# A change to a kernel

A Trainium2 kernel in Tile for eight cores. Each change is traced through the code before it is run; then its result is given, and at the end why.

## The inputs

From the reference program:

~~~python
D_MODEL = 1024
BATCH = 1
SEQ = 256
DEPTH = 2
D_MIX = D_MODEL
CONV_CH = D_MIX // 2
SGU_CH = D_MIX - CONV_CH
CONV_GROUPS = 8
SGU_HEADS = 4
SGU_HEAD_DIM = SGU_CH // SGU_HEADS
CONV_WIDTH = 31
CHUNK = 128
D_IN = 2 * CONV_CH + 2 * SGU_CH
D_FF = 2816
N_EXPERTS = 8
TOP_K = 2
N_DENSE = (DEPTH + 1) // 2
N_MOE = DEPTH // 2
EPS = 1e-6
DEPTH_2 = 1
N_META = 16
BLOCK = 128
PAD = BLOCK - N_META
HEAD_DIM = 64
SB_HEADS = 8
SB_WIDTH = SB_HEADS * HEAD_DIM
SWA_Q_HEADS = 16
SWA_KV_HEADS = 2
SWA_GROUP = SWA_Q_HEADS // SWA_KV_HEADS
SWA_WIDTH = SWA_Q_HEADS * HEAD_DIM
SWA_KV_WIDTH = SWA_KV_HEADS * HEAD_DIM
WINDOW = 128
ROPE_THETA = 10000.0
RMS_EPS = 1e-6
SPLITS = (SB_WIDTH, SB_WIDTH, SB_WIDTH, SWA_WIDTH, SWA_KV_WIDTH, SWA_KV_WIDTH, SB_WIDTH, SWA_WIDTH, D_MODEL, D_MODEL)
IN_COLS = sum(SPLITS)
_drawn_inputs = setup_float32
def setup_float32(seed=0):
    out = dict(first_inputs(seed))
    for name, value in second_inputs(seed + 1).items():
        if name != "x":
            out[name + "_2"] = value
    return out
def setup_float32(seed=0):
    import zlib
    import numpy as np
    out = dict(_drawn_inputs(seed))
    spreads = {}
    factors = {'conv_nb': 3.478,
     'sgu_nb': 3.863,
     'norm_gain_2': 7.977,
     'attn_sinks_2': 8.0,
     'final_norm_gain_2': 2.707}
    for name, (base, spread) in spreads.items():
        noise = np.random.default_rng([zlib.crc32(name.encode()), seed]).standard_normal(out[name].shape)
        drawn = base * np.exp(spread * noise) if base else spread * noise
        out[name] = __import__('jax').numpy.asarray(drawn.astype(out[name].dtype))
    for name, factor in factors.items():
        out[name] = (out[name] * factor).astype(out[name].dtype)
    return out
def setup_inputs():
    return {k: jnp.asarray(v).astype(jnp.bfloat16) for k, v in setup_float32(0).items()}
~~~

## The kernel

This version passes the check below. Parts that the changes do not touch are left out, as marked.

~~~python
import ml_dtypes
import numpy as np
from concourse import mybir
import concourse.bass as bass
BF = mybir.dt.bfloat16
F16 = mybir.dt.float16
F32 = mybir.dt.float32
I32 = mybir.dt.int32
ALU = mybir.AluOpType
AF = mybir.ActivationFunctionType
AX = mybir.AxisListType
EPS = 1e-6
NC8 = ("core_a", "core_b", "hbm")
def input_shard_spec():
    a = NC8
    return {
        "conv_w": (None, None, None, a),
        "conv_b": (None, a),
        "conv_ng": (None, a),
        "conv_nb": (None, a),
        "sgu_ng": (None, a),
        "sgu_nb": (None, a),
# ... lines 23 to 40 left out
def _tables():
    inv = 10000.0 ** (-np.arange(32, dtype=np.float32) / 32)
    pos = np.arange(272, dtype=np.float32)
    ang = inv[:, None] * pos[None, :]
    c, s = np.cos(ang), np.sin(ang)
    cs = np.concatenate([c, c, -s, s], 0)
    i = np.arange(128)
    ident = np.eye(128, dtype=np.float32)
    ustrict = (i[:, None] < i[None, :]).astype(np.float32)
    uincl = (i[:, None] <= i[None, :]).astype(np.float32)
    NEG = -1e30
    sbm = np.where((127 - i)[None, :] >= i[:, None], NEG, 0)
    m = np.arange(16)
    sw0 = np.zeros((128, 144), np.float32)
    sw0[:, :16] = np.where(i[:, None] < 112 + m[None, :], 0, NEG)
    sw0[:, 16:] = np.where(i[None, :] <= i[:, None], 0, NEG)
    sw1 = np.zeros((128, 256), np.float32)
    sw1[:, :128] = np.where(i[None, :] > i[:, None], 0, NEG)
    sw1[:, 128:] = np.where(i[None, :] <= i[:, None], 0, NEG)
    qc = np.concatenate([c, c, c, c], 0)[:, 16:]
    qs = np.concatenate([-s, s, -s, s], 0)[:, 16:]
    swap = ident[:, i ^ 32]
    f32 = np.concatenate([cs, qc, qs], 1).astype(np.float32)
    msk = np.concatenate([sbm, sw0, sw1], 1).astype(ml_dtypes.bfloat16)
    f16 = np.concatenate([ustrict, uincl, swap], 1).astype(np.float16)
    return f32, f16, msk
def kernel(tc, ins, outs):
    nc = tc.nc
    G8 = [list(range(8))]
    V, A, P, T, SY = nc.vector, nc.scalar, nc.gpsimd, nc.tensor, nc.sync
    ET = mybir.EngineType
    tf32, tf16, tmsk = _tables()
    cf32 = nc.inline_tensor(tf32, name="cf32")
    cf16 = nc.inline_tensor(tf16, name="cf16")
    cmsk = nc.inline_tensor(tmsk, name="cmsk")
    from contextlib import ExitStack
    es = ExitStack()
    with es:
        es.enter_context(tc.manual_schedule(engines={ET.SP, ET.Activation, ET.DVE, ET.PE, ET.Pool}))
        cst = es.enter_context(tc.sbuf_pool(name="cst", bufs=1))
        wp = es.enter_context(tc.sbuf_pool(name="wp", bufs=1))
        ap = es.enter_context(tc.sbuf_pool(name="ap", bufs=1))
        tp = es.enter_context(tc.sbuf_pool(name="tp", bufs=3))
        pp = es.enter_context(tc.psum_pool(name="pp", bufs=7))
        pw = es.enter_context(tc.psum_pool(name="pw", bufs=1))
        cnt = [0]
        def psum(shape, dt=F32):
            cnt[0] += 1
            n = 1
            for s in shape[1:]:
                n *= s
            full = pp.tile([128, 512 if dt == F32 else 1024], dt, name=f"ps{cnt[0]}", tag="ps")
            v = full[: shape[0], :n]
            if len(shape) == 3:
                v = v.rearrange("p (a b) -> p a b", a=shape[1])
            return v
        def tmp(shape, dt, tag, bufs=None):
            cnt[0] += 1
            n = 1
            for v_ in shape[1:]:
                n *= v_
            if dt == F32 and 192 <= n <= 280:
                full = tp.tile([128, 280], F32, name=f"{tag}_{cnt[0]}", tag="g", bufs=14)
                v = full[: shape[0], :n]
                return v.rearrange("p (a b) -> p a b", a=shape[1]) if len(shape) == 3 else v
            return tp.tile(list(shape), dt, name=f"{tag}_{cnt[0]}", tag=tag, **({"bufs": bufs} if bufs else {}))
        x_sb = ap.tile([128, 2, 1024], BF, name="x_sb", tag="big4", bufs=1)
        xin = ins["x"][0].rearrange("(s p) f -> p s f", p=128)
        SY.dma_start(out=x_sb[:, 0, :], in_=xin[:, 0, :])
        A.dma_start(out=x_sb[:, 1, :], in_=xin[:, 1, :])
        gmr = cst.tile([8, 128], BF, name="gmr")
        A.dma_start(out=gmr[:], in_=ins["norm_mix"][0].rearrange("(j p) -> j p", j=8))
        pid = SY.partition_id()
        vr = cst.tile([66, 128], BF, name="vr")
        sgw = cst.tile([128, 2, 128], BF, name="sgw")
        c16 = cst.tile([128, 384], F16, name="c16")
        ustr16, uinc16, swap16 = c16[:, 0:128], c16[:, 128:256], c16[:, 256:384]
        sng = cst.tile([128, 2, 64], BF, name="sng")
        snb = cst.tile([128, 2, 64], BF, name="snb")
        cb = cst.tile([1, 2, 64], BF, name="cb")
        sgb = cst.tile([1, 2, 128], BF, name="sgb")
        vr2 = cst.tile([5, 128], BF, name="vr2")
        ones16 = cst.tile([128, 128], F16, name="ones16")
        onesq = cst.tile([128, 128], BF, name="onesq")
        identbf = cst.tile([128, 128], BF, name="identbf")
        Cs = [ap.tile([128, 288], F16, name=f"C{l}") for l in range(2)]
        with tc.manual_schedule(engines={ET.Pool}):
            P.memset(onesq[:], 1.0)
            P.affine_select(out=identbf[:], in_=onesq[:], pattern=[[-1, 128]], base=0, channel_multiplier=1, compare_op=ALU.is_equal, fill=0.0)
            P.dma_start(out=vr[0:62, 0:64], in_=ins["conv_w"].rearrange("l t o c -> (l t o) c"))
            P.dma_start(out=vr[62:64, 0:64], in_=ins["conv_ng"][:, :])
            P.dma_start(out=vr[64:66, 0:64], in_=ins["conv_nb"][:, :])
            P.memset(ones16[:], 1.0)
            for l in range(2):
                P.memset(Cs[l][:, 0:32], 0.0)
# ... lines 136 to 140 left out
        queue, after = [], [None]
        def ld(out, in_):
            i = SY.dma_start(out=out, in_=in_)
            if after[0] is not None:
                tc.add_manual_dep(i.ins, after[0].ins.name, mybir.DependencyInfo(mybir.DependencyClass.Sync, mybir.DependencyReason.DATA), reason="loads wait for the exchange")
                after[0] = None
            return i
        def pump(n, gate=None):
            after[0] = gate
            for _ in range(n):
                if queue:
                    queue.pop(0)()
            after[0] = None
        def load_mixer(l):
            win_v = ins["w_in"][l].rearrange("(j p) f -> p j f", p=128) if l == 0 else ins["w_in"][l].rearrange("(p j) f -> p j f", j=8)
            w = wp.tile([128, 8, 320], BF, name=f"win{l}", tag=f"win{l}")
            for dst, src in (
# ... lines 158 to 165 left out
            o = wp.tile([128, 8, 128], BF, name=f"wout{l}")
# ... lines 167 to 174 left out
        xo = ap.tile([128, 2, 128], BF, name="xo")
# ... lines 176 to 180 left out
        fw = wp.tile([128, 8, 352], BF, name="fwg", tag="shA")
        fu = wp.tile([128, 8, 352], BF, name="fwu", tag="shB")
# ... lines 183 to 185 left out
        fd = wp.tile([128, 3, 1024], BF, name="fwd", tag="shC")
        for k in range(3):
            n = 128 if k < 2 else 96
            queue.append(lambda k=k, n=n: ld(fd[0:n, k, :], ins["ffn_wd"][0, 128 * k : 128 * k + n, :]))
        load_mixer(1)
        rt = cst.tile([128, 8], BF, name="rt")
        CS = cst.tile([128, 272], F32, name="CS")
        iota = cst.tile([128, 256], F16, name="iota")
        qcs = cst.tile([128, 512], F32, name="qcs")
        queue.append(lambda: ld(rt[:], ins["moe_router"][0]))
        mt = cst.tile([16, 1024], BF, name="mt")
        gn2 = cst.tile([128, 8], BF, name="gn2")
        snk = cst.tile([128, 2], BF, name="snk")
        fngb = cst.tile([128, 128], BF, name="fngb")
        msk = cst.tile([128, 528], BF, name="msk")
        sbm, sw0, sw1 = msk[:, 0:128], msk[:, 128:272], msk[:, 272:528]
        def load_expert(c):
            c0 = 256 * c
            w = wp.tile([128, 3, 2048], BF, name=f"mw{cnt[0]}_{c}", tag="mw", bufs=6)
            cnt[0] += 1
            wg = w[:, 0, :].rearrange("p (j f) -> p j f", j=8)
            wu = w[:, 1, :].rearrange("p (j f) -> p j f", j=8)
# ... lines 208 to 211 left out
            for k in range(2):
                queue.append(lambda k=k: ld(wd[:, k, :], ins["moe_wd"][0, 0, c0 + 128 * k : c0 + 128 * k + 128, :]))
            return wg, wu, wd, w
        ring = [load_expert(c) for c in range(6)]
        busy = cst.tile([128, 512], BF, name="busy")
        wps = pw.tile([128, 512], F32, name="wps")
        V.memset(busy[:], 0.0)
        mhalf = cst.tile([128, 4], F32, name="mhalf")
        V.memset(mhalf[:], -0.5)
        facs = cst.tile([128, 4], F32, name="facs")
        for i, c in enumerate((0.125, 0.0625, 0.5, -0.125)):
            V.memset(facs[:, i : i + 1], c)
        mean16 = cst.tile([128, 1], F16, name="mean16")
        V.memset(mean16[:], 1.0 / 1024.0)
        ident16 = cst.tile([128, 128], F16, name="ident16")
        ident32 = cst.tile([128, 128], F32, name="ident32")
        def powh(v, shape):
            y = tmp(shape, F32, "nwy", 6)
            P.tensor_tensor(out=y[:], in0=v, in1=mhalf[: shape[0], : shape[1]], op=ALU.pow)
            return y
        def rsqrt(v, shape, scale=1.0):
            t = tmp(shape, F32, "nwa", 6)
            V.tensor_scalar(out=t[:], in0=v, scalar1=scale, scalar2=EPS, op0=ALU.mult, op1=ALU.add)
            return powh(t[:], shape)
        def bcast_rows(r, dst=None):
            ps = psum([128, 256])
            for s in range(2):
                T.matmul(ps[:, 128 * s : 128 * s + 128], lhsT=r[:, s : s + 1].to_broadcast([128, 128]), rhs=ident32[:], start=True, stop=True)
            rb = tmp([128, 256], F32, "rb") if dst is None else dst
            A.copy(out=rb[:], in_=ps)
            return rb
        def warm(n):
            for _ in range(n):
                T.matmul(wps[:], lhsT=busy[:, 0:128], rhs=busy[:], start=True, stop=True)
        def halves(f):
            r = []
            for s in range(2):
                c = slice(128 * s, 128 * s + 128)
                ps = psum([128, 128])
                f(ps, c)
                r.append((ps, c))
            return r
        turn = [0]
        def opening(outs, stream=None):
            turn[0] += stream is None
            cm = tc.collective(replica_groups=G8, stream=stream or f"s{turn[0] % 2}", shared_outs=outs, sems=len(outs))
            return cm, cm.__enter__()
        def send(pairs, opened=None, stream=None):
            cm, cc = opened or opening([d for d, _, _ in pairs], stream)
            for (d, s_, kw), sem in zip(pairs, cc.sems):
                cc.remote_dma_broadcast_einops(d, s_, remote_sem=sem, **kw)
            for (d, _, _), sem in zip(pairs, cc.sems):
                cc.wait_inc(sem, 16, acquire=[d])
            cm.__exit__(None, None, None)
        def AGP(j):
            return dict(repeat="R (a j) t -> S (R a) j t", sizes=dict(j=j))
        ALLP = dict(repeat="R p c -> S p R c")
        dummy = cst.tile([128, 1], F32, name="dummy")
        def table(f):
            A.activation(out=dummy[:], in_=mhalf[:, 0:1], func=f)
        table(AF.Gelu)
        id2 = cst.tile([128, 64], BF, name="id2")
# ... lines 274 to 277 left out
        junk = ap.tile([128, 1024], BF, name="junk0", tag="xe", bufs=1)
        junk2 = ap.tile([128, 1024], BF, name="junk1", tag="O16", bufs=1)
        warm(4)
        pts = [psum([128, 4, 256], BF), psum([128, 4, 256], BF)]
        pgm = psum([128, 8], BF)
# ... lines 283 to 289 left out
        gm0f = cst.tile([128, 8], F32, name="gm0f")
        V.tensor_copy(gm0f[:], pgm)
        xg = ap.tile([128, 8, 256], F16, name="xg0", tag="xg", bufs=2)
        va = tmp([128, 2], F32, "va", 1)
        for j in (0, 4, 1, 5, 2, 6, 3, 7):
            if j >= 4:
                A.activation(out=xg[:, j, :], in_=pts[j // 4][:, j % 4, :], func=AF.Copy, scale=gm0f[:, j : j + 1])
            else:
                V.tensor_scalar(out=xg[:, j, :], in0=pts[j // 4][:, j % 4, :], scalar1=gm0f[:, j : j + 1], scalar2=None, op0=ALU.mult)
            if j == 0:
                V.tensor_scalar(out=va[:], in0=ss0[:], scalar1=1 / 1024.0, scalar2=EPS, op0=ALU.mult, op1=ALU.add)
# ... lines 301 to 303 left out
        cw2 = cst.tile([128, 2, 16], BF, name="cw2")
        V.memset(cw2[64:128], 0.0)
        vc = cst.tile([128, 66], F32, name="vc")
        cng = [vc[0:64, 62:63], vc[0:64, 63:64]]
        cnb = [vc[0:64, 64:65], vc[0:64, 65:66]]
        Dg = [cst.tile([128, 16, 64], BF, name=f"D{l}") for l in range(2)]
        wsT = [cst.tile([128, 128], F16, name=f"wsT{l}") for l in range(2)]
        def prep_taps():
            V.tensor_copy(vr[:, 64:128], vr[:, 0:64])
            pvr = psum([128, 66], BF)
            T.transpose(pvr, vr[:], identbf[0:66, 0:66])
            V.tensor_copy(vc[:], pvr)
            vcl = vc[:, 0:62].rearrange("p (l t) -> p l t", l=2)
            V.tensor_scalar(out=cw2[0:64], in0=vcl[0:64, :, 0:31:2], scalar1=0.5, scalar2=None, op0=ALU.mult)
            V.tensor_scalar(out=cw2[64:128, :, 0:15], in0=vcl[64:128, :, 1:31:2], scalar1=0.5, scalar2=None, op0=ALU.mult)
        def diag(eng, l, i0=0, i1=16):
            eng.tensor_tensor(out=Dg[l][:, i0:i1, :], in0=id2[:].unsqueeze(1).to_broadcast([128, i1 - i0, 64]), in1=cw2[:, l, i0:i1].unsqueeze(2).to_broadcast([128, i1 - i0, 64]), op=ALU.mult)
        xres = ap.tile([128, 256], F32, name="xres0", tag="xres", bufs=2)
        nfc = cst.tile([128, 5], F32, name="nfc")
        nf = [nfc[:, 0:1], nfc[:, 1:2]]
        nm1, nfin, ng2c = nfc[:, 2:3], nfc[:, 3:4], nfc[:, 4:5]
        def prep_res():
            pxo = psum([128, 256], BF)
            for s in range(2):
                T.transpose(pxo[:, 128 * s : 128 * s + 128], xo[:, s, :], identbf[:])
            V.tensor_copy(xres[:], pxo)
            pn = psum([128, 5], BF)
            T.transpose(pn, vr2[:], identbf[0:5, 0:5])
            V.tensor_copy(nfc[:], pn)
        def prep_sgu():
            pw = psum([128, 2, 128], BF)
            for l in range(2):
                T.transpose(pw[:, l, :], sgw[:, l, :], identbf[:])
            for l in range(2):
                V.tensor_tensor(out=wsT[l][:], in0=pw[:, l, :], in1=uinc16, op=ALU.mult)
        def scaled(x, g):
            xg_ = tmp([128, 256], F32, "xrg")
            P.tensor_scalar(out=xg_[:], in0=x[:], scalar1=g, scalar2=None, op0=ALU.mult)
            return xg_
        def mixer(l, xg, get_r, xres, nwarm, nload, jord=range(8), early=None, mid=None, after=None):
            w = win[l]
            jord = list(jord)
            Y = ap.tile([128, 8, 256], F16, name=f"Y{l}", tag="Y", bufs=1)
            hv = len(xg.shape) == 4
            pag = psum([128, 256])
            for j in jord:
                T.matmul(pag, lhsT=w[:, j, 0:128], rhs=xg[:, :, j, :] if hv else xg[:, j, :], start=(j == jord[0]), stop=(j == jord[-1]))
                if early and j == jord[3]:
                    early()
            r = get_r()
            yopen = opening([Y[64:128], Y[0:64]])
            Rb = bcast_rows(r)
            puv = []
            for s in range(2):
                ps = psum([128, 192])
                for j in range(8):
                    T.matmul(ps, lhsT=xg[:, s, j, :] if hv else xg[:, j, 128 * s : 128 * s + 128], rhs=w[:, j, 128:320], start=(j == 0), stop=(j == 7))
                puv.append(ps)
            ag = tmp([128, 256], F32, "ag")
# ... lines 363 to 365 left out
            C = Cs[l]
# ... lines 367 to 411 left out
            ys = ap.tile([64, 256], F16, name=f"ys{l}")
            V.tensor_copy(ys[:], pys)
            yc = ap.tile([64, 256], F16, name=f"yc{l}")
            pump(nload, A.activation(out=yc[:], in_=pn, func=AF.Silu, scale=cng[l], bias=cnb[l]))
            send([(Y[64:128], ys[:], AGP(8)), (Y[0:64], yc[:], AGP(8))], yopen)
            if after:
                after()
            warm(nwarm)
            return halves(lambda ps, c: [T.matmul(ps, lhsT=wout[l][:, j, :], rhs=Y[:, j, c], start=(j == 0), stop=(j == 7)) for j in range(8)])
        def token_sum(ST, n):
            ss = tmp([128, n], F32, f"ssr{n}", 2)
            V.tensor_reduce(out=ss[:], in_=ST[:].rearrange("p r c -> p c r"), axis=AX.X, op=ALU.add)
            return ss
        def gained(out, pss, gcol, xrg):
            for ps, c in pss:
                V.scalar_tensor_tensor(out=out[:, c], in0=ps, scalar=gcol, in1=xrg[:, c], op0=ALU.mult, op1=ALU.add)
        def residual_gather(pss, x, xrg, gcol, name, nload, nbusy):
            h16 = tmp([128, 256], F16, "h16", 2)
            xn = ap.tile([128, 256], F32, name="x" + name, tag="xres", bufs=2)
# ... lines 431 to 435 left out
            pump(nload, i)
            warm(nbusy)
            pst = psum([128, 2])
            for s in range(2):
# ... lines 440 to 442 left out
            XG = ap.tile([128, 2, 8, 128], F16, name="xg" + name, tag="xg", bufs=2)
            ST = ap.tile([128, 8, 2], F32, name="st" + name, tag="st", bufs=2)
            send([(XG[:, 0], h16[:, 0:128], AGP(8)), (XG[:, 1], h16[:, 128:256], AGP(8)), (ST[:], s16[:], ALLP)])
            return xn, XG, lambda: powh(token_sum(ST, 2)[:], [128, 2])
        xrg0 = []
        def early0():
            prep_taps()
            diag(P, 0, 0, 9)
        def after0():
            prep_res()
            xrg0.append(scaled(xres, nf[0]))
        po = mixer(0, xg, lambda: r, xres, 8, 4, (0, 4, 1, 5, 2, 6, 3, 7), early0, prep_sgu, after0)
        xm, XG, get_r = residual_gather(po, xres, xrg0[0], nf[0], "f0", 11, 3)
        PT = ap.tile([128, 2, 8, 128], F16, name="PT0", tag="big4", bufs=1)
        RX = ap.tile([128, 2, 8, 128], F16, name="rx0", tag="RX", bufs=1)
        fT = ap.tile([128, 2, 3, 128], F16, name="fT", tag="xe", bufs=1)
        fh = ap.tile([128, 1024], F16, name="fh", tag="O16", bufs=1)[:, 0:768].rearrange("p (s f) -> p s f", s=2)
        V.memset(fh[:, :, 352:384], 0.0)
        def ffn_in(w, s):
            ps = psum([128, 352])
            for j in range(8):
                T.matmul(ps, lhsT=XG[:, s, j, :], rhs=w[:, j, :], start=(j == 0), stop=(j == 7))
            return ps
        def ffn_act(s, pg, pu):
            sg = ap.tile([128, 512], F32, name=f"fsg{s}", tag="eq", bufs=1)[:, 0:352]
            A.activation(out=sg, in_=pg, func=AF.Silu, scale=r[:, s : s + 1])
            V.scalar_tensor_tensor(out=fh[:, s, 0:352], in0=pu, scalar=r[:, s : s + 1], in1=sg, op0=ALU.mult, op1=ALU.mult)
        def ffn_turn(s):
            pt = psum([128, 3, 128], F16)
            for t in range(3):
                T.transpose(pt[:, t, :], fh[:, s, 128 * t : 128 * t + 128], ident16[:])
            V.tensor_copy(fT[:, s], pt)
        def ffn_down(s):
            for g in range(2):
                if g and not s:
                    ffn_turn(1)
                ps = psum([128, 4, 128])
                for S in range(4):
                    for t in range(3):
                        cw = (128, 128, 96)[t]
                        d0 = 512 * g + 128 * S
                        T.matmul(ps[:, S, :], lhsT=fd[0:cw, t, d0 : d0 + 128], rhs=fT[0:cw, s, t, :], start=(t == 0), stop=(t == 2))
                i = (V.tensor_copy if g else A.copy)(out=PT[:, s, 4 * g : 4 * g + 4, :], in_=ps)
            return i
        pg0 = ffn_in(fw, 0)
        r = get_r()
# ... lines 489 to 498 left out
        table(AF.Gelu)
        send([(RX[:, s], PT[:, s], dict(rearrange="R p S t -> S p R t")) for s in range(2)])
        ps = []
        for s in range(2):
            warm(4 if s else 1)
            p_ = psum([128, 128])
            for j in range(8):
                T.matmul(p_, lhsT=ident16[:], rhs=RX[:, s, j, :], start=(j == 0), stop=(j == 7))
            ps.append((p_, slice(128 * s, 128 * s + 128)))
        xf, XG, get_r = residual_gather(ps, xm, xmg, nm1, "m1", 11, 2)
        xfg = scaled(xf, nf[1])
        rtg = cst.tile([128, 8], F32, name="rtg")
        V.tensor_scalar(out=rtg[:], in0=rt[:], scalar1=nf[1], scalar2=None, op0=ALU.mult)
        ngc = cst.tile([128, 1], F32, name="ngc")
        V.tensor_tensor(out=ngc[:], in0=nfin, in1=ng2c, op=ALU.mult)
        nfin2 = cst.tile([128, 1], F32, name="nfin2")
# ... lines 515 to 517 left out
        oh = cst.tile([128, 8], F32, name="oh")
        V.memset(oh[:], 0.0)
        V.memset(oh[:, bass.ds(vpid, 1)], 1.0)
        warm(5)
        W2A = wp.tile([128, 8, 256], BF, name="W2A", tag="shA")
        W2B = wp.tile([128, 8, 128], BF, name="W2B", tag="shB")
        W2C = wp.tile([128, 8, 256], BF, name="W2C", tag="shC")
        w2v = ins["w_in_2"][0].rearrange("(p j) f -> p j f", j=8)
        quarter = pid // 4
        def ldw2(dst, d0, src, n):
            queue.append(lambda: ld(dst[:, :, d0 : d0 + n], w2v[:, :, bass.ds(src, n)]))
        wtail = wp.tile([128, 2560], BF, name="wtail", tag="win0")
# ... lines 530 to 532 left out
        def load_small():
            queue.append(lambda: (ld(mt[:], ins["meta_tokens_2"][:, :]), ld(gn2[:], ins["norm_gain_2"][0].rearrange("(p j) -> p j", j=8))))
        def load_keys():
            ldw2(W2A, 128, 2560 + quarter * 64, 64)
            queue.append(lambda: ld(CS[:], cf32[:, 0:272]))
            ldw2(W2A, 0, 512 + pid * 64, 64)
            ldw2(W2B, 0, 1536 + pid * 128, 128)
        def load_queries():
            ldw2(W2A, 64, pid * 64, 64)
            ldw2(W2D, 192, 1024 + pid * 64, 64)
            queue.append(lambda: ld(qcs[:], cf32[:, 272:784]))
            ldw2(W2D, 256, 2688 + quarter * 64, 64)
            queue.append(lambda: (ld(msk[:], cmsk[:]), ld(snk[:], ins["attn_sinks_2"][:, :].to_broadcast([128, 2]))))
            ldw2(W2D, 0, 2816 + pid * 64, 64)
            ldw2(W2D, 64, 3328 + pid * 128, 128)
        def load_last():
            queue.append(lambda: ld(wbw, ins["w_branch_swa_2"][0].rearrange("(p j) f -> p j f", j=8)))
            queue.append(lambda: ld(wbs, ins["w_branch_sb_2"][0].rearrange("(p j) f -> p j f", j=4)))
            ldw2(W2C, 0, 4352 + pid * 128, 128)
            ldw2(W2C, 128, 5376 + pid * 128, 128)
            queue.append(lambda: ld(fngb[:], ins["final_norm_gain_2"][:].rearrange("(a f) -> a f", a=1).to_broadcast([128, 128])))
            queue.append(lambda: ld(wo2, ins["w_out_2"][0].rearrange("(p j) f -> p j f", j=8)))
        po = mixer(1, XG, get_r, xf, 5, 4)
        W2D = wp.tile([128, 8, 320], BF, name="W2D", tag="win1")
        load_small()
        xm = ap.tile([128, 256], F32, name="xm1", tag="xres", bufs=2)
        for ps, c in po:
            V.tensor_tensor(out=xm[:, c], in0=xf[:, c], in1=ps, op=ALU.add)
        hi = tmp([128, 256], F16, "h16", 2)
        gained(hi, po, nf[1], xfg)
        sq = tmp([128, 256], BF, "sq", 2)
        A.activation(out=sq[:], in_=xm[:], func=AF.Square)
        warm(2)
        prt = psum([128, 2, 9])
        for s in range(2):
# ... lines 568 to 570 left out
        PK = ap.tile([128, 2, 9], F32, name="PK")
# ... lines 572 to 575 left out
        XP = ap.tile([128, 2, 128], F16, name="XP")
        i = V.tensor_copy(XP[:], pxt)
        pump(len(queue), i)
        XT = ap.tile([128, 8, 2, 128], F16, name="XT", tag="xg", bufs=2)
        PR = ap.tile([128, 8, 18], F32, name="PR")
        send([(PR[:], PK[:].rearrange("p s c -> p (s c)"), ALLP),
              (XT[:].rearrange("p r s f -> p r (s f)"), XP[:].rearrange("p s f -> p (s f)"), ALLP)])
        warm(8)
        raw = token_sum(PR, 18)[:].rearrange("p (s c) -> p s c", s=2)
        rin = tmp([128, 2], F32, "rin", 1)
# ... lines 586 to 599 left out
        T.matmul(ppos[:, 2, :], lhsT=ones16[:], rhs=mask[:, 1, :], start=False, stop=True)
        warm(1)
        mr = tmp([128, 2], F32, "mr", 1)
        V.tensor_tensor(out=mr[:], in0=mask[:, :, 8], in1=r[:], op=ALU.mult)
        pos = ap.tile([128, 2, 9], F32, name="pos")
        gate = ap.tile([128, 2, 9], F32, name="gate")
        K = ap.tile([128, 272], F16, name="Ksb")
        Q = ap.tile([128, 256], F16, name="Qsb")
        Kw = ap.tile([128, 272], F16, name="Kw")
        VV = ap.tile([128, 3, 128], F16, name="VV")
        def gates():
# ... lines 611 to 625 left out
            cnt_i = ap.tile([128, 1], I32, name="cnti")
            V.tensor_copy(cnt_i[:], mxc[:])
            return cnt_i
        idd = cst.tile([128, 2, 64], F16, name="idd")
        def meta_path():
            gn2f = cst.tile([128, 8], F32, name="gn2f")
# ... lines 632 to 635 left out
            mn = ap.tile([128, 1024], F16, name="mnorm", tag="eq", bufs=1)[0:16, :]
# ... lines 637 to 643 left out
            XM = ap.tile([128, 8, 16], F16, name="XM")
            V.tensor_tensor(out=XM[:], in0=pmt, in1=gn2f[:].unsqueeze(2).to_broadcast([128, 8, 16]), op=ALU.mult)
            xmeta.append(XM)
            yield
        xmeta = []
        def meta_keys(XM):
            pm = psum([128, 2, 128])
            for j in range(8):
                T.matmul(pm[0:64, 0, 0:16], lhsT=W2A[:, j, 0:64], rhs=XM[:, j, :], start=(j == 0), stop=(j == 7))
            for j in range(8):
                T.matmul(pm[:, 1, 0:16], lhsT=W2A[:, j, 128:256], rhs=XM[:, j, :], start=(j == 0), stop=(j == 7))
            return pm
        def meta_rotate(pm):
            t16 = tmp([128, 16], F16, "mt16", 1)
            V.tensor_tensor(out=t16[:], in0=pm[:, 1, 0:16], in1=CS[:, 0:16], op=ALU.mult)
            V.tensor_copy(K[0:64, 0:16], pm[0:64, 0, 0:16])
            pr = psum([128, 16])
            T.matmul(pr, lhsT=idd[:].rearrange("p a b -> p (a b)"), rhs=t16[:], start=True, stop=True)
            V.tensor_copy(Kw[:, 0:16], pr)
        def combine_matrices(base, SR):
            for s in range(2):
                eq = ap.tile([128, 8, 128], F16, name=f"eq{base}{s}", tag="eq", bufs=1)
                V.tensor_tensor(out=eq[:], in0=iota[:, base : base + 128].unsqueeze(1).to_broadcast([128, 8, 128]), in1=pos[:, s, 0:8].unsqueeze(2).to_broadcast([128, 8, 128]), op=ALU.is_equal)
                yield
                P.tensor_tensor(out=eq[:], in0=eq[:], in1=gate[:, s, 0:8].unsqueeze(2).to_broadcast([128, 8, 128]), op=ALU.mult)
                yield
                pS = psum([128, 8, 128], F16)
                for e in range(8):
                    T.transpose(pS[:, e, :], eq[:, e, :], ident16[:])
                V.tensor_copy(SR[:, :, 128 * s : 128 * s + 128], pS)
                yield
        def gather_tokens(base):
            Gt = tmp([128, 2, 128], F16, "Gt", 1)
            for s in range(2):
                V.tensor_scalar(out=Gt[:, s, :], in0=iota[:, base : base + 128], scalar1=ppos[:, s, 8:9] if base == 0 else pos[:, s, 8:9], scalar2=mr[:, s : s + 1], op0=ALU.is_equal, op1=ALU.mult)
            xe = ap.tile([128, 8, 128], F16, name=f"xe{base}", tag="xe", bufs=1)
            for b in range(4):
                ps = psum([128, 2, 128])
                for j in range(2):
                    for s in range(2):
                        T.matmul(ps[:, j, :], lhsT=XT[:, 2 * b + j, s, :], rhs=Gt[:, s, :], start=(s == 0), stop=(s == 1))
                (A.copy if b % 2 == 0 else V.tensor_copy)(out=xe[:, 2 * b : 2 * b + 2, :], in_=ps)
            return xe
        def scatter_send(base, po, tag):
            O16 = ap.tile([128, 8, 128], F16, name=f"O16{base}", tag="O16", bufs=1)
            A.copy(out=O16[:, 0:4, :], in_=po[0].rearrange("p (a b) -> p a b", a=4))
            i = V.tensor_copy(O16[:, 4:8, :], po[1].rearrange("p (a b) -> p a b", a=4))
            if base == 0:
                load_queries()
                load_last()
                pump(2, i)
            RE = ap.tile([128, 8, 128], F16, name=f"RE{base}", **tag)
            send([(RE[:], O16[:], dict(rearrange="R p S t -> S p R t"))], stream="rest" if base else None)
            return RE
        def combine(RE, SR):
            return halves(lambda ps, c: [T.matmul(ps, lhsT=RE[:, e, :], rhs=SR[:, e, c], start=(e == 0), stop=(e == 7)) for e in range(8)])
        def chain(*gs):
            for g in gs:
                yield from g
        SR = ap.tile([128, 8, 256], F16, name="SR", tag="big4", bufs=1)
        xe = gather_tokens(0)
        cnt_i = gates()
        side = chain(combine_matrices(0, SR), meta_path())
        po = [psum([128, 512]), psum([128, 512])]
        fe = ap.tile([128, 22, 128], F16, name="fe0", tag="fe", bufs=1)
        tq = ap.tile([128, 2, 256], F16, name="tq")
        for v in (tq[64:128, 0, :], tq[0:64, 1, :], K[64:128, :], Q[64:128, :], VV[:, 0, :]):
            P.memset(v, 0.0)
        pump(len(queue))
        xmn = ap.tile([128, 256], F32, name="xmn", tag="xa", bufs=1)
        P.tensor_scalar(out=xmn[:], in0=xm[:], scalar1=ngc[:], scalar2=None, op0=ALU.mult)
        def down(c):
            for i, h in ((0, 0), (0, 1), (1, 0), (1, 1)) if c < 10 else ((0, 0), (1, 0), (0, 1), (1, 1)):
                t = 2 * c + i
                T.matmul(po[h], lhsT=fe[:, t, :], rhs=ring[c][2][:, i, 512 * h : 512 * h + 512], start=(t == 0), stop=(t == 21), skip_group_check=True)
            if c + 6 < 11:
                ring.append(load_expert(c + 6))
                if c + 6 == 10:
                    load_keys()
                pump(len(queue))
        for c in range(11):
            wg, wu = ring[c][0:2]
            pg = psum([128, 2, 128])
            pu = psum([128, 2, 128])
            for (pz, wz) in ((pg, wg), (pu, wu)):
                for i in range(2):
                    for j in range(8):
                        T.matmul(pz[:, i, :], lhsT=wz[:, j, 128 * i : 128 * i + 128], rhs=xe[:, j, :], start=(j == 0), stop=(j == 7))
            if c > 0:
                down(c - 1)
            sg = tmp([128, 2, 128], F32, "msg")
            A.activation(out=sg[:], in_=pg, func=AF.Silu)
            V.tensor_tensor(out=fe[:, 2 * c : 2 * c + 2, :], in0=pu, in1=sg[:], op=ALU.mult)
            next(side, None)
        most = nc.values_load(cnt_i[0:1, 0:1], min_val=0, max_val=256)
        down(10)
        for _ in side:
            pass
        RE = scatter_send(0, po, dict(tag="RX", bufs=1))
        rest = list(queue)
        queue.clear()
        with tc.If(most > 128):
            SR1 = ap.tile([128, 8, 256], F16, name="SR1", tag="Y", bufs=1)
            for _ in combine_matrices(128, SR1):
                pass
            xe1 = gather_tokens(128)
            oacc = ap.tile([128, 2, 512], F32, name="oacc", tag="fe", bufs=1)
            V.memset(oacc[:], 0.0)
            with tc.For_i(0, 2816, 256, hint_engines=()) as c0:
                w = wp.tile([128, 3, 2048], BF, name="mwo", tag="mw", bufs=6)
                for i, nm in enumerate(("moe_wg", "moe_wu")):
                    ld(w[:, i, :].rearrange("p (j f) -> p j f", j=8), ins[nm][0, 0].rearrange("(j p) f -> p j f", p=128)[:, :, bass.ds(c0, 256)])
                wd = w[:, 2, :].rearrange("p (k f) -> p k f", k=2)
                for k in range(2):
                    ld(wd[:, k, :], ins["moe_wd"][0, 0, bass.ds(c0 + 128 * k, 128), :])
                ph = psum([128, 512])
                for j in range(8):
                    T.matmul(ph, lhsT=xe1[:, j, :], rhs=w[:, 0:2, 256 * j : 256 * j + 256], start=(j == 0), stop=(j == 7))
                sg = tmp([128, 256], F32, "sg")
                A.activation(out=sg[:], in_=ph[:, 0:256], func=AF.Silu)
                f1 = tmp([128, 256], F16, "h16", 2)
                V.tensor_tensor(out=f1[:], in0=ph[:, 256:512], in1=sg[:], op=ALU.mult)
                pt = psum([128, 2, 128], F16)
                for i in range(2):
                    T.transpose(pt[:, i, :], f1[:, 128 * i : 128 * i + 128], ident16[:])
                ft = tmp([128, 2, 128], F16, "sq", 2)
                V.tensor_copy(ft[:], pt)
                for h in range(2):
                    pd = psum([128, 512])
                    for i in range(2):
                        T.matmul(pd, lhsT=ft[:, i, :], rhs=wd[:, i, 512 * h : 512 * h + 512], start=(i == 0), stop=(i == 1))
                    V.tensor_tensor(out=oacc[:, h, :], in0=oacc[:, h, :], in1=pd, op=ALU.add)
            RE1 = scatter_send(128, [oacc[:, 0, :], oacc[:, 1, :]], dict(tag="xg", bufs=2))
            for ps, c in combine(RE1, SR1):
                V.tensor_tensor(out=xm[:, c], in0=xm[:, c], in1=ps, op=ALU.add)
                gained(xmn, [(ps, c)], ngc[:], xmn)
        queue.extend(rest)
        XN = ap.tile([128, 2, 8, 128], F16, name="XN", tag="fe", bufs=1)
        ST2 = ap.tile([128, 8, 4], F32, name="ST2")
        nopen = opening([XN[:, 0], XN[:, 1], ST2[:]])
        V.tensor_copy(W2A[:, :, 192:224], W2A[:, :, 160:192])
        V.tensor_copy(W2A[:, :, 224:256], W2A[:, :, 128:160])
        warm(5)
        pacc = combine(RE, SR)
        table(AF.Exp)
        pm = meta_keys(xmeta[0])
        warm(1)
        xn16 = tmp([128, 256], F16, "h16", 2)
        gained(xn16, pacc, ngc[:], xmn)
        x2 = ap.tile([128, 256], F32, name="x2")
        for ps, c in pacc:
            V.tensor_tensor(out=x2[:, c], in0=xm[:, c], in1=ps, op=ALU.add)
        sq1 = tmp([128, 256], BF, "sq", 2)
        i = A.activation(out=sq1[:], in_=x2[:], func=AF.Square)
        pump(len(queue), i)
        sq2 = tmp([128, 256], BF, "sq", 2)
        V.scalar_tensor_tensor(out=sq2[:], in0=x2[:], scalar=nfin2[:], in1=x2[:], op0=ALU.mult, op1=ALU.mult)
        meta_rotate(pm)
        ps = psum([128, 2, 2])
        for s in range(2):
            for i, sq in enumerate((sq1, sq2)):
                T.matmul(ps[:, s, i : i + 1], lhsT=sq[:, 128 * s : 128 * s + 128], rhs=mean16[:], start=True, stop=True)
        s2p = tmp([128, 2, 2], F32, "s2p", 1)
        V.tensor_scalar(out=s2p[:, 0, :], in0=ps[:, :, 0], scalar1=EPS / 8, scalar2=None, op0=ALU.add)
        V.scalar_tensor_tensor(out=s2p[:, 1, :], in0=s2p[:, 0, :], scalar=EPS, in1=ps[:, :, 1], op0=ALU.mult, op1=ALU.add)
        send([(XN[:, 0], xn16[:, 0:128], AGP(8)), (XN[:, 1], xn16[:, 128:256], AGP(8)), (ST2[:], s2p[:].rearrange("p c s -> p (c s)"), ALLP)], nopen)
        xa = ap.tile([128, 256], F32, name="xa", tag="xa", bufs=1)
        A.activation(out=xa[:], in_=x2[:], func=AF.Copy, scale=nfin)
        ss = token_sum(ST2, 4)
        S2 = powh(ss[:, 2:4], [128, 2])
        r1 = powh(ss[:, 0:2], [128, 2])
        pkw, pq = psum([128, 256]), psum([128, 256])
        for s in range(2):
            for ps, w, c0 in ((pkw, W2A, 128), (pq, W2B, 0)):
                for j in range(8):
                    T.matmul(ps[:, 128 * s : 128 * s + 128], lhsT=w[:, j, c0 : c0 + 128], rhs=XN[:, s, j, :], start=(j == 0), stop=(j == 7))
        tk = tmp([128, 256], F16, "tk", 1)
        V.tensor_tensor(out=tk[:], in0=pkw, in1=CS[:, 16:272], op=ALU.mult)
        sh = tmp([128, 2], BF, "sh", 1)
        V.tensor_copy(sh[:], S2[:])
        sl = tmp([128, 2], BF, "sl", 1)
        V.tensor_tensor(out=sl[:], in0=S2[:], in1=sh[:], op=ALU.subtract)
        SX = tmp([128, 4, 2], F32, "SX", 1)
        V.tensor_tensor(out=SX[:], in0=facs[:].unsqueeze(2).to_broadcast([128, 4, 2]), in1=S2[:].unsqueeze(1).to_broadcast([128, 4, 2]), op=ALU.mult)
        S8, S16, hS, nS8 = SX[:, 0, :], SX[:, 1, :], SX[:, 2, :], SX[:, 3, :]
        nsnk = tmp([128, 2], F32, "nsnk", 1)
        P.tensor_scalar(out=nsnk[:], in0=snk[:], scalar1=-1.0, scalar2=None, op0=ALU.mult)
        Scs = [tmp([128, 280], F32, "Sc", 2) for _ in range(2)]
        for b in range(2):
            P.memset(Scs[b][:, 0:1], 1.0)
        q16 = tmp([128, 256], F16, "q16", 1)
        A.copy(out=q16[:], in_=pq)
        qcos = tmp([128, 256], F16, "qcos", 1)
        V.tensor_tensor(out=qcos[:], in0=pq, in1=qcs[:, 0:256], op=ALU.mult)
        pS = psum([128, 256])
        for b in range(2):
            for i, v in enumerate((sh, sl)):
                T.matmul(pS[:, 128 * b : 128 * b + 128], lhsT=v[:, b : b + 1].to_broadcast([128, 128]), rhs=identbf[:], start=(i == 0), stop=(i == 1))
        Sb = ap.tile([128, 256], F32, name="Sb")
        A.copy(out=Sb[:], in_=pS)
        pkr = psum([128, 256])
        T.matmul(pkr, lhsT=idd[:].rearrange("p a b -> p (a b)"), rhs=tk[:], start=True, stop=True)
        pqr = psum([128, 256])
        T.matmul(pqr, lhsT=swap16, rhs=q16[:], start=True, stop=True)
        V.tensor_tensor(out=Kw[:, 16:272], in0=pkr, in1=Sb[:], op=ALU.mult)
        qsin = tmp([128, 256], F16, "qsin", 1)
# ... lines 850 to 857 left out
        def gate_matmuls(b):
            pg = psum([128, 192])
            for j in range(8):
                T.matmul(pg, lhsT=XN[:, b, j, :], rhs=W2D[:, j, 0:192], start=(j == 0), stop=(j == 7))
            return pg
        def value_matmuls(s):
            pv = psum([128, 128])
            for j in range(8):
                T.matmul(pv, lhsT=XN[:, s, j, :], rhs=W2D[:, j, 192:320], start=(j == 0), stop=(j == 7))
            return pv
        pvm = psum([16, 128])
        for j in range(8):
# ... lines 870 to 891 left out
        def row_max(b):
            V.tensor_reduce(out=mx[:, b, :], in_=psw[b][:, :, 0 : bands[b][0]], axis=AX.X, op=ALU.max)
        def minus_max(b):
            V.scalar_tensor_tensor(out=nm[:, b, :], in0=mx[:, b, :], scalar=nS8[:, b : b + 1], in1=nsnk[:], op0=ALU.mult, op1=ALU.min)
        def exps(b):
            n = bands[b][0]
            A.activation(out=bbs[b][:, 0 : 144 + 128 * b], in_=pzs[b][:, 0 : 144 + 128 * b], func=AF.Tanh, scale=S16[:, b : b + 1])
            p16 = tmp([128, 2, 256], F16, "swp16", 2)
            for h in range(2):
                A.activation(out=p16[:, h, 0:n], in_=psw[b][:, h, 0:n], func=AF.Exp, scale=S8[:, b : b + 1], bias=nm[:, b, h : h + 1], accum_out=sm_[:, b, h : h + 1])
            pr.append(p16)
        def beta(b):
            n = 144 + 128 * b
            V.tensor_scalar(out=bbs[b][:, 0:n], in0=bbs[b][:, 0:n], scalar1=-0.5, scalar2=0.5, op0=ALU.mult, op1=ALU.add)
        def stick(b):
            n = 144 + 128 * b
            Sc = Scs[b]
            V.tensor_tensor_scan(out=Sc[:, 1 : n + 1], data0=bbs[b][:, 0:n], data1=bbs[b][:, 0:n], initial=1.0, op0=ALU.mult, op1=ALU.bypass)
            W = tmp([128, 272], F16, "Wsb", 2)
            P.tensor_tensor(out=W[:, (n - 1) :: -1] if b else W[:, 143::-1], in0=Sc[:, 0:n], in1=Sc[:, 1 : n + 1], op=ALU.subtract)
            Ws.append(W)
        def values(s, pv):
            V.tensor_scalar(out=VV[:, 1 + s, :], in0=pv, scalar1=S2[:, s : s + 1], scalar2=None, op0=ALU.mult)
# ... lines 915 to 942 left out
        for b in range(2):
            z_ = ap.tile([128, 192], F32, name=f"sz{b}")
# ... lines 945 to 947 left out
        for b in range(2):
            ch = ((0, 0), (1, 16)) if b == 0 else ((1, 0), (2, 128))
            pt = [psum([128, 2, 128], F16) for _ in range(2)]
            for i, (vi, c0) in enumerate(ch):
# ... lines 952 to 954 left out
            A.copy(out=PTt[:, 0], in_=pt[0])
            (V.tensor_copy if b else A.copy)(out=PTt[:, 1], in_=pt[1])
            pts.append((PTt, ch))
        sgs = []
        def merge_gate(i):
            ps = psum([128, 256])
            zs = tmp([128, 256], F32, "gs", 2)
            o = ap.tile([128, 256], F32, name=f"sgm{i}")
            sgs.append(o)
            for half in range(2):
                for j in range(4 * half, 4 * half + 4):
                    T.matmul(ps, lhsT=W2C[:, j, 128 * i : 128 * i + 128], rhs=XN[:, :, j, :], start=(j == 0), stop=(j == 7))
                if half == 1:
                    V.tensor_tensor(out=zs[:], in0=ps, in1=Sb[:], op=ALU.mult)
                    A.activation(out=o[:], in_=zs[:], func=AF.Tanh, scale=0.5)
                yield
# ... lines 971 to 983 left out
        ot = ap.tile([128, 2, 192], BF, name="ot")
        osw = ap.tile([128, 256], BF, name="osw")
        pow_ = psum([128, 256], BF)
        for b, W in enumerate(Ws):
# ... lines 988 to 991 left out
            WT = tmp([128, 3, 128], F16, "WT", 2)
# ... lines 993 to 1004 left out
        osb = ap.tile([64, 256], BF, name="osb")
# ... lines 1006 to 1013 left out
        OB = ap.tile([128, 4, 256], BF, name="OB", tag="O16", bufs=1)
        OW = ap.tile([128, 8, 256], BF, name="OW", tag="Y", bufs=1)
        send([(OW[:], osw[:], AGP(8)), (OB[:], osb[:], AGP(4))])
        pyw = psum([128, 256])
        for j in range(8):
# ... lines 1019 to 1022 left out
        mg = ap.tile([128, 256], BF, name="mg")
        pyb = halves(lambda ps, c: [T.matmul(ps, lhsT=wbs[:, j, :], rhs=OB[:, j, c], start=(j == 0), stop=(j == 3)) for j in range(4)])
        for ps, c in pyb:
            V.scalar_tensor_tensor(out=t1[:, c], in0=sgs[0][:, c], scalar=1.0, in1=ps, op0=ALU.add, op1=ALU.mult)
            V.tensor_tensor(out=mg[:, c], in0=t1[:, c], in1=t2[:, c], op=ALU.add)
        MG = ap.tile([128, 2, 8, 128], BF, name="MG", tag="RX", bufs=1)
        send([(MG[:, s], mg[:, 128 * s : 128 * s + 128], AGP(8)) for s in range(2)])
        pxa = psum([128, 2, 128])
        for s in range(2):
            T.transpose(pxa[:, s, :], xa[:, 128 * s : 128 * s + 128], ident32[:])
        xtok = ap.tile([128, 2, 128], F32, name="xtok")
        for s in range(2):
            A.activation(out=xtok[:, s, :], in_=pxa[:, s, :], func=AF.Copy, scale=r1[:, s : s + 1])
        warm(5)
        hh = ap.tile([128, 2, 128], F32, name="hh")
        sf = ap.tile([128, 2], F32, name="sf")
        fjunk = ap.tile([128, 2, 128], F16, name="fjunk")
        hg = ap.tile([128, 2, 128], F16, name="hg")
# ... lines 1041 to 1047 left out
        FF = ap.tile([128, 2, 8, 128], F16, name="FF", tag="xg", bufs=2)
        SF = ap.tile([128, 8, 2], F32, name="SF", tag="st", bufs=2)
        send([(FF[:, 0], hg[:, 0, :], ALLP), (SF[:], sf[:], ALLP), (FF[:, 1], hg[:, 1, :], ALLP)])
        rf = rsqrt(token_sum(SF, 2)[:], [128, 2])
        ob = ap.tile([128, 2, 1024], BF, name="ob", tag="big4", bufs=1)
        outv = outs[0][0].rearrange("(s p) f -> p s f", p=128)
        for s in range(2):
            for h in range(2):
                V.tensor_scalar(out=ob[:, s, 512 * h : 512 * h + 512].rearrange("p (r f) -> p r f", r=4), in0=FF[:, s, 4 * h : 4 * h + 4], scalar1=rf[:, s : s + 1], scalar2=None, op0=ALU.mult)
                (SY if h else A).dma_start(out=outv[:, s, 512 * h : 512 * h + 512], in_=ob[:, s, 512 * h : 512 * h + 512])
~~~

## The check

Each version is built for the chip and then run in the instruction-level simulator with its race detector on. The run must end, and the outputs must be finite and agree with the reference within bounds. A version can fail by a data race, a semaphore race, a deadlock, NaN or inf, wrong values, a read of memory that it has not written, or a refusal by the build. The simulator fills memory that was never written with NaN and refuses most reads of bytes that still belong to an earlier tile. Tile gives a tile its slot at its first write; tiles of one tag take their slots in the order in which the code first writes them, while other ready work may be reordered; a deadlock over slots is found when the kernel is built.

## Change 1, to the kernel above

~~~diff
--- before.py
+++ after.py
@@ -84,12 +84,17 @@
         pp = es.enter_context(tc.psum_pool(name="pp", bufs=7))
         pw = es.enter_context(tc.psum_pool(name="pw", bufs=1))
         cnt = [0]
+        banks = {}
         def psum(shape, dt=F32):
             cnt[0] += 1
             n = 1
             for s in shape[1:]:
                 n *= s
-            full = pp.tile([128, 512 if dt == F32 else 1024], dt, name=f"ps{cnt[0]}", tag="ps")
+            if banks:
+                banks[dt].append(banks[dt].pop(0))
+                full = banks[dt][0]
+            else:
+                full = pp.tile([128, 512 if dt == F32 else 1024], dt, name=f"ps{cnt[0]}", tag="ps")
             v = full[: shape[0], :n]
             if len(shape) == 3:
                 v = v.rearrange("p (a b) -> p a b", a=shape[1])
@@ -684,7 +689,7 @@
                         T.matmul(ps[:, j, :], lhsT=XT[:, 2 * b + j, s, :], rhs=Gt[:, s, :], start=(s == 0), stop=(s == 1))
                 (A.copy if b % 2 == 0 else V.tensor_copy)(out=xe[:, 2 * b : 2 * b + 2, :], in_=ps)
             return xe
-        def scatter_send(base, po, tag):
+        def scatter_send(base, po, RE, opened):
             O16 = ap.tile([128, 8, 128], F16, name=f"O16{base}", tag="O16", bufs=1)
             A.copy(out=O16[:, 0:4, :], in_=po[0].rearrange("p (a b) -> p a b", a=4))
             i = V.tensor_copy(O16[:, 4:8, :], po[1].rearrange("p (a b) -> p a b", a=4))
@@ -692,9 +697,7 @@
                 load_queries()
                 load_last()
                 pump(2, i)
-            RE = ap.tile([128, 8, 128], F16, name=f"RE{base}", **tag)
-            send([(RE[:], O16[:], dict(rearrange="R p S t -> S p R t"))], stream="rest" if base else None)
-            return RE
+            send([(RE[:], O16[:], dict(rearrange="R p S t -> S p R t"))], opened)
         def combine(RE, SR):
             return halves(lambda ps, c: [T.matmul(ps, lhsT=RE[:, e, :], rhs=SR[:, e, c], start=(e == 0), stop=(e == 7)) for e in range(8)])
         def chain(*gs):
@@ -739,15 +742,16 @@
         down(10)
         for _ in side:
             pass
-        RE = scatter_send(0, po, dict(tag="RX", bufs=1))
         rest = list(queue)
         queue.clear()
         with tc.If(most > 128):
+            for dt, n in ((F32, 2), (F16, 1)):
+                banks[dt] = [pp.tile([128, 512 if dt == F32 else 1024], dt, name=f"rest{n}{i}", tag="ps") for i in range(n)]
             SR1 = ap.tile([128, 8, 256], F16, name="SR1", tag="Y", bufs=1)
             for _ in combine_matrices(128, SR1):
                 pass
             xe1 = gather_tokens(128)
-            oacc = ap.tile([128, 2, 512], F32, name="oacc", tag="fe", bufs=1)
+            oacc = ap.tile([128, 2, 512], F32, name="oacc", tag="RX", bufs=1)
             V.memset(oacc[:], 0.0)
             with tc.For_i(0, 2816, 256, hint_engines=()) as c0:
                 w = wp.tile([128, 3, 2048], BF, name="mwo", tag="mw", bufs=6)
@@ -773,11 +777,16 @@
                     for i in range(2):
                         T.matmul(pd, lhsT=ft[:, i, :], rhs=wd[:, i, 512 * h : 512 * h + 512], start=(i == 0), stop=(i == 1))
                     V.tensor_tensor(out=oacc[:, h, :], in0=oacc[:, h, :], in1=pd, op=ALU.add)
-            RE1 = scatter_send(128, [oacc[:, 0, :], oacc[:, 1, :]], dict(tag="xg", bufs=2))
+            RE1 = ap.tile([128, 8, 128], F16, name="RE1", tag="xg", bufs=2)
+            scatter_send(128, [oacc[:, 0, :], oacc[:, 1, :]], RE1, opening([RE1[:]], "rest"))
             for ps, c in combine(RE1, SR1):
                 V.tensor_tensor(out=xm[:, c], in0=xm[:, c], in1=ps, op=ALU.add)
                 gained(xmn, [(ps, c)], ngc[:], xmn)
+        banks.clear()
         queue.extend(rest)
+        RE = ap.tile([128, 8, 128], F16, name="RE0", tag="RX", bufs=1)
+        reopen = opening([RE[:]])
+        scatter_send(0, po, RE, reopen)
         XN = ap.tile([128, 2, 8, 128], F16, name="XN", tag="fe", bufs=1)
         ST2 = ap.tile([128, 8, 4], F32, name="ST2")
         nopen = opening([XN[:, 0], XN[:, 1], ST2[:]])
@@ -787,7 +796,7 @@
         pacc = combine(RE, SR)
         table(AF.Exp)
         pm = meta_keys(xmeta[0])
-        warm(1)
+        warm(3)
         xn16 = tmp([128, 256], F16, "h16", 2)
         gained(xn16, pacc, ngc[:], xmn)
         x2 = ap.tile([128, 256], F32, name="x2")
@@ -803,6 +812,7 @@
         for s in range(2):
             for i, sq in enumerate((sq1, sq2)):
                 T.matmul(ps[:, s, i : i + 1], lhsT=sq[:, 128 * s : 128 * s + 128], rhs=mean16[:], start=True, stop=True)
+        warm(1)
         s2p = tmp([128, 2, 2], F32, "s2p", 1)
         V.tensor_scalar(out=s2p[:, 0, :], in0=ps[:, :, 0], scalar1=EPS / 8, scalar2=None, op0=ALU.add)
         V.scalar_tensor_tensor(out=s2p[:, 1, :], in0=s2p[:, 0, :], scalar=EPS, in1=ps[:, :, 1], op0=ALU.mult, op1=ALU.add)
~~~

### Trace

1. Hunks in order.
 - `banks = {}`; `psum` now rotates a prebuilt list when `banks` is non-empty, else takes a `pp` tile, tag "ps" (7 slots).
 - `scatter_send` takes `RE` and an opened collective; it no longer allocates `RE` or chooses a stream.
 - `RE = scatter_send(0, ...)` leaves its place before the `If`.
 - Inside the `If`: two F32 tiles and one F16 tile, tag "ps"; `oacc` moves from tag "fe" to "RX".
 - `RE1` (tag "xg") is allocated and opened on "rest" before the call.
 - After the `If`: `banks.clear()`, then `RE0` (tag "RX"), `opening([RE[:]])`, `scatter_send(0, ...)`.
 - `warm(1)` becomes `warm(3)`, and a `warm(1)` is added; both write only `wps`.

2. The rotation. `banks[dt].append(banks[dt].pop(0)); full = banks[dt][0]`. With [a, b] the first call gives b, the next a, the next b. With one F16 tile it always gives that tile. While the comprehension fills `banks`, it calls `pp.tile` directly. Does any call in the `If` ask for BF, which would be a KeyError? The calls are `pS` (F16), `gather_tokens` (F32), `ph` (F32), `pt` (F16), `pd` (F32) and `halves` (F32). No BF is asked for. Shapes: `pS` is 8 × 128 = 1024 F16, exactly 2048 bytes; `ph` and `pd` are 512 F32, also 2048 bytes. All fit one bank.

3. Are two results ever live in one F32 bank? `gather_tokens(128)` makes four tiles b, a, b, a, each copied to `xe` right after its matmuls; the third has to wait for the first copy, a WAR on one tile, which Tile orders with a semaphore. In the loop body, traced once: `ph` takes b, `pd` for h=0 takes a, `pd` for h=1 takes b. `ph` is read by the Silu and by the multiply giving `f1`; `pd` needs `ft`, which comes from `f1`, so the second reader has finished, and the Silu result `sg` feeds that same multiply. Trip 2 (c0=256) and the last (c0=2560) repeat this; the back edge is a full barrier. `combine(RE1, SR1)` calls `halves`: two consecutive takes, one of each bank, so both stay live apart. No overwrite.

4. The F16 bank. `combine_matrices(128, ...)` writes eight transposes, then `V.tensor_copy(SR[...], pS)`; s=1 writes the same bank after that copy. Can a transpose meet the copy on the bank? The tile is one and the same, so the access history orders them. In the loop `pt` is copied to `ft` before the next trip. Closed.

5. Accumulation bits. Each group starts with `start=True`; the groups in one bank (`ps[:, j, :]`) run one after the other and none stays open. The Trainium skill's PSUM page says a `first_mm` clears only bits, not data, so a finished neighbouring slice keeps its values. Closed.

6. PSUM slots. `po` holds 2 through the whole `If`, since its readers moved after it. The `If` adds 3: 5 of 7. Could anything else be held? `pg`/`pu` of c=10 are read by Silu and the multiply before `down(10)`; `ppos` is read in `gather_tokens(0)` and perhaps in `gates` (partly left out), both earlier in the code; `side` is drained before. During the expert loop `po` is already held while many `pg`/`pu` come and go, so holding two tiles long does not block the tag. After the `If`, `pacc` needs 2 while `po` is released by the O16 copies that stand before it. No cycle.

7. Do the contents of `po` survive the `If`? All its matmuls end with `stop=(t == 21)` in `down(10)`. The matmuls in the `If` write only the three `rest` tiles, which have other slots; `wps` is in `pw`. Survives.

8. `oacc` in "RX". Size 2 × 512 × 4 = 4096 bytes; `rx0` is 2 × 8 × 128 × 2 = 4096, so the tag does not grow. `rx0` was last read in the FFN reduction, long before. `RE0`, the next tile of the tag, is first written after the `If`; `oacc` is last read by the O16 copies of `scatter_send(128, ...)`. Could a peer's remote write reach `RE0` while this core still uses `oacc`? `opening([RE[:]])` names `RE0` as a shared out and is written after the `If`, so the ready signal to peers follows release of the slot. Ordered.

9. "fe": `fe0` now goes straight to `XN`, opened after the `If`; `down(10)` is the last reader of `fe0`. "xg" (2 slots): `XT` stays until `gather_tokens(128)`, `RE1` takes the other slot, that of the `XG` read in the second mixer. Opening `RE1` before the O16 copies needs nothing from those copies, so no wait loops.

10. "O16", one slot: `junk1`, then `fh`, then `O16128` if the branch runs, then `O160`, then `OB`. Does `O160` overwrite `O16128` while its outgoing DMA still reads? They are different tiles of one tag, and a release depends on all accessors, the send included. Closed.

11. Collectives. The order is now "rest" then the `RE0` exchange then `nopen`. `turn` rises once for `RE0` and once for `nopen`, as many as previously, so their streams s0/s1 still alternate; "rest" does not touch `turn`. `opened or opening(...)` receives a non-empty tuple, so nothing opens twice. `cm.__exit__` closes `RE0` before `nopen` opens. Do all cores take the same branch? `most` comes from `gates`, partly left out; the condition is unaltered, and `RE0` itself is now outside either branch.

12. Queue. When `rest = list(queue)` runs, `down(4)` had called `load_keys` and pumped everything, so `rest` is empty. `load_queries` and `load_last` are now queued by `scatter_send(0, ...)` after `queue.extend(rest)`; `pump(2, i)` issues two and `pump(len(queue), i)` the rest. Readers `qcs`, `W2D`, `snk`, `msk`, `W2C` all come after that pump. `W2A[:, :, 64:128]` is loaded by the first; `meta_keys` reads 0:64 and 128:256, of which `load_keys` loads 0:64 and 128:192, and two `V.tensor_copy` calls write 192:256 before it. Every byte is written before its read.

13. `RE` is written by the exchange, waited with `wait_inc(sem, 16, acquire=[d])`, then read by `combine(RE, SR)`. In the `If`, `xm` and `xmn` receive the rest tokens first and `pacc` adds afterwards; addition is into the same bytes in order. Both sums remain. The extra `warm` matmuls write `wps` on one in-order engine.

14. The riskiest new access is the peers' write into `RE0` over the slot of `oacc`; it is closed by `reopen = opening([RE[:]])` standing after the `If`. Next is the longer hold of `po`, closed by 2 + 3 of 7 slots. No fault was found; a pass is the forecast, with some doubt left for the builder's handling of a PSUM tile held across the branch.

Verdict before the run: it passes the check (chance of passing: 85 in 100).

### Result

The version passed the check.

## Why change 1 passed

A near version deadlocked:

~~~text
concourse.bass_interp.DeadlockException: Deadlock detected!
Tile ps161_1562 (needed by I-1557, BassTileConditionalBlock from kernel.py::742) is waiting for a slot of tag 'ps' of pool 'pp' (bufs=7); only 2 of that tag's slots are held (by ps115_993, ps116_994), but this control-flow block can't start until as many are free as its body uses.
If the tiles on a line above must be live at the same time, raise bufs= for their tag or give some of them another tag.
Core 0, ins I-1685, InstRemoteDMABroadcastHostgenTriggerAnt from kernel.py::258 deadlocked waiting for instruction I-1557, BassTileConditionalBlock from kernel.py::742 to start in instruction I-1685
[cut]
~~~

From that version to this one:

~~~diff
--- before.py
+++ after.py
@@ -85,4 +85,5 @@
         pw = es.enter_context(tc.psum_pool(name="pw", bufs=1))
         cnt = [0]
+        banks = {}
         def psum(shape, dt=F32):
             cnt[0] += 1
@@ -90,5 +91,9 @@
             for s in shape[1:]:
                 n *= s
-            full = pp.tile([128, 512 if dt == F32 else 1024], dt, name=f"ps{cnt[0]}", tag="ps")
+            if banks:
+                banks[dt].append(banks[dt].pop(0))
+                full = banks[dt][0]
+            else:
+                full = pp.tile([128, 512 if dt == F32 else 1024], dt, name=f"ps{cnt[0]}", tag="ps")
             v = full[: shape[0], :n]
             if len(shape) == 3:
@@ -741,9 +746,11 @@
         queue.clear()
         with tc.If(most > 128):
+            for dt, n in ((F32, 2), (F16, 1)):
+                banks[dt] = [pp.tile([128, 512 if dt == F32 else 1024], dt, name=f"rest{n}{i}", tag="ps") for i in range(n)]
             SR1 = ap.tile([128, 8, 256], F16, name="SR1", tag="Y", bufs=1)
             for _ in combine_matrices(128, SR1):
                 pass
             xe1 = gather_tokens(128)
-            oacc = ap.tile([128, 2, 512], F32, name="oacc", tag="fe", bufs=1)
+            oacc = ap.tile([128, 2, 512], F32, name="oacc", tag="RX", bufs=1)
             V.memset(oacc[:], 0.0)
             with tc.For_i(0, 2816, 256, hint_engines=()) as c0:
@@ -776,4 +783,5 @@
                 V.tensor_tensor(out=xm[:, c], in0=xm[:, c], in1=ps, op=ALU.add)
                 gained(xmn, [(ps, c)], ngc[:], xmn)
+        banks.clear()
         queue.extend(rest)
         RE = ap.tile([128, 8, 128], F16, name="RE0", tag="RX", bufs=1)
~~~

The change moves `scatter_send(0, po, RE, reopen)` behind `with tc.If(most > 128):`. The two `po` tiles, first written in `down(0)`, therefore stay held across the block, since their readers are the O16 copies written after it.

The rule comes from the message: a control-flow block "can't start until as many are free as its body uses". Seven slots less the two held leave five.

In the near version every `psum` call in the body made its own "ps" tile. The code gives 2 `pS`, 4 in `gather_tokens`, `ph`, `pt`, 2 `pd` and 2 in `combine`: 12 tiles. That version evidently needed more than five slots at entry. The count of tiles is not the count of slots: the kernel before change 1 made the same 12 in this block and passed with seven slots, with `po` read before the block. Its message reports two held, ps115_993 and ps116_994, which are likely `po`. The block waits for them, while the copies that would release them follow it.

What keeps this version right is `for dt, n in ((F32, 2), (F16, 1)):` with the rotation in `psum`. The body then needs 3 tiles, and 2 + 3 = 5 of 7. Each rotated result is consumed before its bank comes round again, and `banks.clear()` gives later calls their own tiles.

Before the change, `scatter_send(0, ...)` read `po` ahead of the `If`. The near run does not isolate the move of `oacc` to tag "RX".

On a chip. No chip run of this version is shown, and a pass in the simulator leaves that open.

The trace in hindsight. Step 6 decided it with the count 2 + 3 = 5 of 7, and step 3 showed that two F32 banks suffice. The entry rule was missing. Step 6's "holding two tiles long does not block the tag" holds for the expert loop, but it does not carry over to a control-flow block in general: two held tiles did block the near version's block, and here only the body's 3 tiles leave room.

Step 13's "addition is into the same bytes" is false: the later sums go to `xn16` and `x2`, while `xmn` and `xm` are only read there. The order it needs still holds.

The pass settles step 14's doubt about a PSUM tile held across the branch. Step 11 left the source of `most` to left-out lines of `gates`.

To carry over. When work is moved past a `tc.If` so that PSUM tiles stay live across it, add the tiles held to the slots of that tag that the body uses, and compare the sum with `bufs`, because the block needs its slots free before it starts. The number of distinct tiles in the body is an upper bound on those slots.
